# A change to a kernel

A Trainium2 kernel in Tile. Each change is traced through the code before it is run; then its result is given, and at the end why.

## The inputs

From the reference program:

~~~python
D_MODEL = 1024
BATCH = 1
SEQ = 256
DEPTH = 2
DEC_BATCH = 1
DEC_SEQ = 1024
PAST_LEN = 256
GRID_W = 64
N_MIXERS = 2
N_GLA = (DEPTH + 1) // 2
N_ATT = DEPTH // 2
GLA_HEADS = 4
GLA_DK = D_MODEL // 2 // GLA_HEADS
GLA_DV = D_MODEL // GLA_HEADS
GLA_RANK = 16
GLA_TAU = 16.0
GLA_CHUNK = 64
GLA_QD = GLA_HEADS * GLA_DK
GLA_VD = GLA_HEADS * GLA_DV
GLA_IN = 2 * GLA_QD + 2 * GLA_VD
HEAD_DIM = 128
ATT_HEADS = D_MODEL // HEAD_DIM
ATT_KV_HEADS = ATT_HEADS // 4
ATT_QD = ATT_HEADS * HEAD_DIM
ATT_KD = ATT_KV_HEADS * HEAD_DIM
ATT_IN = 2 * ATT_QD + 2 * ATT_KD
Q_BLOCK = 128
ROPE_THETA = 10000.0
EPS = 1e-6
kernel_name = "hybrid_gla_gqa_diffusion_step"
_drawn_inputs = setup_inputs
def setup_inputs(seed: int = 0) -> dict:
    key = jax.random.key(seed)
    ks = jax.random.split(key, 24)
    f32 = jnp.float32
    nrm = lambda k, shape, s: jax.random.normal(k, shape, f32) * s
    return {
        "x_prompt": nrm(ks[0], (BATCH, SEQ, D_MODEL), 1.0),
        "x_sample": nrm(ks[1], (DEC_BATCH, DEC_SEQ, D_MODEL), 1.0),
        "state_gla": nrm(ks[2], (DEC_BATCH, N_GLA, 2, GLA_HEADS, GLA_DK, GLA_DV), 1.0),
        "cache_k": nrm(ks[3], (DEC_BATCH, N_ATT, PAST_LEN, ATT_KV_HEADS, HEAD_DIM), 1.0),
        "cache_v": nrm(ks[4], (DEC_BATCH, N_ATT, PAST_LEN, ATT_KV_HEADS, HEAD_DIM), 1.0),
        "c": nrm(ks[5], (DEC_BATCH, D_MODEL), 1.0),
        "c_ctx": nrm(ks[6], (D_MODEL,), 1.0),
        "norm_g": 1.0 + nrm(ks[7], (DEPTH, D_MODEL), 0.1),
        "w_ada": nrm(ks[8], (DEPTH, D_MODEL, 3 * D_MODEL), 0.5 * D_MODEL ** -0.5),
        "b_ada": nrm(ks[9], (DEPTH, 3 * D_MODEL), 0.02),
        "gla_w_in": nrm(ks[10], (N_GLA, D_MODEL, GLA_IN), D_MODEL ** -0.5),
        "gla_wa1": nrm(ks[11], (N_GLA, 2, D_MODEL, GLA_RANK), D_MODEL ** -0.5),
        "gla_wa2": nrm(ks[12], (N_GLA, 2, GLA_RANK, GLA_QD), GLA_RANK ** -0.5),
        "gla_ba": nrm(ks[13], (N_GLA, 2, GLA_QD), 0.1),
        "gla_onorm": 1.0 + nrm(ks[14], (N_GLA, GLA_DV), 0.1),
        "gla_w_out": nrm(ks[15], (N_GLA, GLA_VD, D_MODEL), GLA_VD ** -0.5),
        "att_w_in": nrm(ks[16], (N_ATT, D_MODEL, ATT_IN), D_MODEL ** -0.5),
        "att_qnorm": 1.0 + nrm(ks[17], (N_ATT, HEAD_DIM), 0.1),
        "att_knorm": 1.0 + nrm(ks[18], (N_ATT, HEAD_DIM), 0.1),
        "att_w_out": nrm(ks[19], (N_ATT, ATT_QD, D_MODEL), ATT_QD ** -0.5),
    }
def setup_inputs(seed=0):
    import zlib
    import numpy as np
    out = dict(_drawn_inputs(seed))
    spreads = {}
    factors = {'state_gla': 8.0, 'cache_k': 8.0, 'cache_v': 8.0, 'gla_onorm': 2.789, 'att_qnorm': 8.0}
    for name, (base, spread) in spreads.items():
        noise = np.random.default_rng([zlib.crc32(name.encode()), seed]).standard_normal(out[name].shape)
        drawn = base * np.exp(spread * noise) if base else spread * noise
        out[name] = __import__('jax').numpy.asarray(drawn.astype(out[name].dtype))
    for name, factor in factors.items():
        out[name] = (out[name] * factor).astype(out[name].dtype)
    return out
~~~

## The kernel

This version passes the check below. Parts that the changes do not touch are left out, as marked.

~~~python
from contextlib import ExitStack, contextmanager
import concourse.bass as bass
import concourse.tile as tile
from concourse import mybir
from concourse._compat import with_exitstack
F16 = mybir.dt.float16
BF16 = mybir.dt.bfloat16
F32 = mybir.dt.float32
I32 = mybir.dt.int32
AF = mybir.ActivationFunctionType
ALU = mybir.AluOpType
AX = mybir.AxisListType
PSUM = bass.MemoryType.PSUM
DRAM = bass.MemoryType.DRAM
P = 128
D = 1024
KT = D // P
TP, TS = 256, 1024
T = TP + TS
NT = T // P
NTP = TP // P
PAST = 256
GH, DK, DV, RANK = 4, 128, 256, 16
GQ, GV = GH * DK, GH * DV
HD, AH, KVH = 128, 8, 2
EPS = 1e-6
CHUNKS = [(256, 512), (768, 512), (0, 256)]
GROUPS = [(2, 4), (6, 4), (0, 2)]
PIECES = (
# ... lines 30 to 32 left out
WO = (30, 32, 36, 38)
PREP = (42, 43, 45, 46)
EARLY = (45, 47)
AHEAD = (3, 5, 7, 9, 13, 15, 17, 19, 21, 23, 25, 27, 29, 31)
OUT = (1, 0, 2, 3, 4)
NEAR = 4
SECOND = 1
LATER = {
# ... lines 41 to 107 left out
ADA = tuple((0, b) for b in (8, 9, 10, 11)) + tuple((1, b) for b in (4, 5, 6, 7, 0, 1, 2, 3, 8, 9, 10, 11))
G_SCALE = 32.0
E14 = 14 << 23
C268 = 268 << 23
TC = {"schedule_with_timeline_sim": True}
LN_EXP_SET = 6
class K:
    def __init__(self, ctx, tc, I, O, dbg=None):
        self.ctx, self.tc, self.nc, self.I, self.O, self.dbg = ctx, tc, tc.nc, I, O, dbg or {}
        self.n, self.held = 0, {}
        self.ahead = {}
    def pool(self, name, bufs=1, space=None, ctx=None, side=None):
        kw = {"reuse_waits": "tile"} if space is None else {"space": space}
        if side:
            kw["side"] = side
        if space == PSUM:
            kw["reuse_waits"] = "tile"
        return (ctx or self.ctx).enter_context(self.tc.tile_pool(name=name, bufs=bufs, **kw))
    def t(self, pool, shape, dt, tag, bufs=None):
        self.n += 1
        kw = {} if bufs is None else {"bufs": bufs}
        return pool.tile(shape, dt, tag=tag, name=f"{tag}_{self.n}", **kw)
    def bank(self, tag, bufs=None):
        if tag in self.held:
            return self.held.pop(tag)
        return self.t(self.ps, [P, 512], F32, tag, 2 if tag == "mm" else bufs)
    @contextmanager
    def later(self, name):
        n = LATER.get(name, 0)
        self.tc.cur_priority += n
        yield
        self.tc.cur_priority -= n
    def placed(self, name, f, *a):
        with self.later(name):
            return f(*a)
    def pow2(self, mx, n=1, cross=True):
        nc, sp = self.nc, self.small
        if cross:
# ... lines 146 to 163 left out
        inv = self.t(sp, [P, n], I32, "p2i", bufs=12)
        nc.vector.tensor_scalar(inv, e, E14, None, ALU.subtract)
        return s.bitcast(F32), inv.bitcast(F32)
    def mulcol(self, a, b, pool, tag, const=None, bufs=None):
        o = self.t(pool, [P, 1], F32, tag, bufs)
        if const is None:
            self.nc.vector.tensor_tensor(o, a, b, ALU.mult)
        else:
            self.nc.vector.tensor_scalar(o, a, b, const, ALU.mult, ALU.mult)
        return o
    def rstd(self, ssq, n, tag):
        nc = self.nc
        w = ssq.shape[1]
        a = self.t(self.sm, [P, w], F32, tag + "a")
        nc.vector.tensor_scalar(a, ssq, 1.0 / n, EPS, ALU.mult, ALU.add)
        r = self.t(self.sm, [P, w], F32, tag)
        nc.gpsimd.tensor_tensor(r, a, self.mhalf[:, 0:w], ALU.pow)
        return r
    def mm3(self, out, lhs, rhs, n=KT):
        for k in range(n):
            lh, ll = lhs(k)
            rh, rl = rhs(k)
            for j, (a, b) in enumerate(((lh, rh), (lh, rl), (ll, rh))):
                self.pe = self.nc.tensor.matmul(out, a, b, start=k == 0 and j == 0, stop=k == n - 1 and j == 2).ins
    def hT(self, k, a, n):
        return self.hT_hi[:, k, a : a + n], self.hT_lo[:, k, a : a + n]
    def wtile(self, place):
        a, b = place if isinstance(place, tuple) else (place, place)
        hi = self.t(self.wp, [P, KT, 512], F16, f"whi{a}")
        lo = self.t(self.wp, [P, KT, 512], F16, f"wlo{b}")
        return hi, lo, [None, None]
    def stage(self, ap):
        st = self.t(self.wst, [P, KT, 256], F32, "wst")
        self.nc.sync.dma_start(st, ap)
        return st
    def scale(self, st):
        nc = self.nc
        mx = self.t(self.small, [P, 4], F32, "wmx")
        for j in range(4):
            nc.vector.tensor_reduce(
                mx[:, j : j + 1], st[:, 2 * j : 2 * j + 2, :], AX.XY, ALU.max, apply_absolute_value=True
            )
        m = self.t(self.small, [P, 1], F32, "wm1")
        nc.vector.tensor_reduce(m, mx, AX.X, ALU.max)
        return self.pow2(m)
# ... lines 209 to 229 left out
    def fill(self, w, j, st):
        nc = self.nc
        s, w[2][j] = self.scale(st)
        h = KT // 4
        for i in range(4):
            a, n = slice(i * h, i * h + h), slice(256 * j, 256 * j + 256)
            hi, lo = w[0][:, a, n], w[1][:, a, n]
            act = nc.scalar.activation(hi, st[:, a, :], AF.Copy, scale=s)
            dve = nc.vector.scalar_tensor_tensor(lo, st[:, a, :], s, hi, ALU.mult, ALU.subtract)
        return act.ins, dve.ins
    def split_ahead(self, name, j, st):
        nc = self.nc
        s, inv = self.scale(st)
# ... lines 243 to 259 left out
    def wload(self, name, place, later=None):
        d, inv = self.ahead.pop(name)
        w = self.wtile(place)[0:2]
        if later is None:
            for j, t in enumerate(w):
                self.nc.sync.dma_start(t, d[:, j])
        else:
            h = KT // 2
            later += [(t[:, a : a + h], d[:, j, a : a + h]) for j, t in enumerate(w) for a in (0, h)]
        return *w, inv
    def logsig(self, x, n, tag="ls"):
        nc = self.nc
        u = self.t(self.ew, [P, n], F32, tag)
        nc.scalar.activation(u, x, AF.Abs)
        nc.scalar.activation(u, u, AF.Exp, scale=-1.0)
        nc.scalar.activation(u, u, AF.Ln, bias=1.0)
        nc.vector.scalar_tensor_tensor(u, x, 0.0, u, ALU.min, ALU.subtract)
        return u
    def silu(self, x, n, tag="ls"):
        nc = self.nc
        u = self.logsig(x, n, tag)
        nc.scalar.activation(u, u, AF.Exp)
        nc.vector.tensor_tensor(x, x, u, ALU.mult)
# ... lines 283 to 297 left out
    def idle_steps(self, n, after):
        t = self.ident.bitcast(F16)
        with self.tc.issue_after(after):
            for _ in range(n):
                last = self.nc.tensor.matmul(self.spare[:, 0:256], t[:, 0:P], t, start=True, stop=True)
        return last.ins
    def mod_rows(self, rows, k0):
        if k0 == 0:
            self.mod_ps = [self.bank("A"), self.bank("kt")]
        for k, r in enumerate(rows, k0):
            for a, ps in enumerate(self.mod_ps):
                for j in range(4):
                    b = D * a + 256 * j
                    self.mod_mm = self.nc.tensor.matmul(
                        ps[32 * j : 32 * j + 32, 0:256], self.cst[:, k, :], r[:, b : b + 256],
                        start=k == 0, stop=k == KT - 1, tile_position=(0, 32 * j), skip_group_check=True,
                    ).ins
# ... lines 315 to 327 left out
    def ada_load(self, l, b, to):
        self.nc.sync.dma_start(to, self.I["w_ada"][ADA.index((l, b))])
        return l, b, to
    def gemv(self, l, b, to):
        nc = self.nc
        ps = self.bank("mm")
        for k in range(KT):
            j = k % 4
            nc.tensor.matmul(
                ps[32 * j : 32 * j + 32, 0:256], self.cst[:, k, :], to[:, k, :],
                start=k < 4, stop=k >= 4, tile_position=(0, 32 * j), skip_group_check=True,
            )
        m = self.t(self.ew, [P, 256], F32, "mod", bufs=1)
        nc.scalar.copy(m, ps[:, 0:256])
        nc.sync.dma_start(self.md_d[l, :, 256 * b : 256 * b + 256], m)
# ... lines 343 to 355 left out
    def mod_sum(self, md, bias, tag):
        nc = self.nc
        n = md.shape[1]
        m = self.t(self.const, [P, n, 2, KT], F32, tag)
        for a in range(n):
            nc.vector.tensor_reduce(m[:, a], md[:, a].rearrange("p j i k -> p i k j"), AX.X, ALU.add)
        nc.vector.tensor_tensor(m, m, bias.unsqueeze(2).to_broadcast([P, n, 2, KT]), ALU.add)
        return m
    def gate_store(self, l, m):
        self.nc.sync.dma_start(self.gt_d[l].rearrange("i (p k) -> p i k", k=KT), m)
    def gate_rows(self, l, md, bias, _):
        self.gate_store(l, self.mod_sum(md, bias, "gm")[:, 0])
    def mod_rows_out(self, l, md, bias, gn):
        m = self.mod_sum(md, bias, "mod1")
        self.gate_store(l, m[:, 2])
        gb = self.t(self.const, [P, 2, 2, KT], F32, "gb1")
        c = self.t(self.const, [P, 1], F32, "invh1")
        s, inv = self.fit(m[:, 0], m[:, 1], gb[:, 0], gn.unsqueeze(1).to_broadcast([P, 2, KT]))
        self.nc.vector.tensor_scalar(gb[:, 1], m[:, 0], s, None, ALU.mult)
        self.nc.vector.tensor_scalar(gb[:, 0], gb[:, 0], s, None, ALU.mult)
        self.nc.vector.tensor_copy(c, inv)
        for j in range(2):
            self.nc.sync.dma_start(self.gb_d[j].rearrange("i (p k) -> p i k", k=KT), gb[:, j])
        self.inv_h1 = c
    def fit(self, sh, sc, g, gn):
        nc, sp = self.nc, self.small
        nc.vector.scalar_tensor_tensor(g, sc, 1.0, gn, ALU.add, ALU.mult)
        m = self.t(sp, [P, 2], F32, "wmx")
        for j, t in enumerate((sh, g)):
            nc.vector.tensor_reduce(m[:, j : j + 1], t, AX.XY, ALU.max, apply_absolute_value=True)
        mx = self.t(sp, [P, 1], F32, "af_m", bufs=1)
        nc.vector.scalar_tensor_tensor(mx, m[:, 1:2], 32.0, m[:, 0:1], ALU.mult, ALU.add)
        return self.pow2(mx)
    def affine(self):
        nc, sp, mod = self.nc, self.const, self.modT
        gb = self.t(sp, [P, 2, 2, KT], F32, "gb0")
        g, sh = (gb[:, j].rearrange("p i k -> p k i") for j in range(2))
        s, inv = self.fit(mod[:, 0:8, :], mod[:, 8:16, :], g, self.gT.unsqueeze(2).to_broadcast([P, KT, 2]))
        nc.vector.tensor_scalar(sh, mod[:, 0:8, :], s, None, ALU.mult)
        nc.vector.tensor_scalar(g, g, s, None, ALU.mult)
        c = self.t(sp, [P, 1], F32, "invh0")
        nc.vector.tensor_copy(c, inv)
        return g, sh, c
    def rows_load(self, i):
        t = self.gb.rearrange("p k n -> p (k n)").bitcast(F32)
        self.gbr = [t[:, D * j : D * j + D] for j in range(2)]
        for j in range(2):
            self.nc.sync.dma_start(self.gbr[j], self.gb_d[j, i : i + 1, :].to_broadcast([P, D]))
    def mod_tile(self, i, x, parts, after=None):
# ... lines 405 to 410 left out
        with ExitStack() as c:
            if after is not None:
                c.enter_context(self.tc.issue_after(after))
            nc.vector.scalar_tensor_tensor(x, x, r, g, ALU.mult, ALU.mult)
            cuts = [slice(512 * j, 512 * j + 512) for j in range(2)]
            for a in cuts:
                nc.vector.tensor_tensor(x[:, a], x[:, a], b[:, a], ALU.add)
# ... lines 418 to 422 left out
    def early_mod(self, i, x, parts):
        self.nc.scalar.dma_start(self.x1_d[i], x)
        self.mod_tile(i, x, parts)
    def normalise(self, xs, junk):
        nc = self.nc
        n = len(xs)
        ssq = self.t(self.sm, [P, n], F32, f"nt_s{n}", bufs=2)
        for j, x in enumerate(xs):
            nc.scalar.activation(junk, x, AF.Square, accum_out=ssq[:, j : j + 1])
        r = self.rstd(ssq, D, f"nt_r{n}")
        for j, x in enumerate(xs):
            last = nc.vector.tensor_scalar(x, x, r[:, j : j + 1], None, ALU.mult)
        return last.ins
    def transpose(self, xs, k, tag):
        ps = self.bank(tag)
        for j, x in enumerate(xs):
            self.nc.tensor.transpose(ps[:, j * P : j * P + P], x[:, k * P : k * P + P], self.ident)
        return ps[:, 0 : len(xs) * P]
    def modulate(self, xT, k, t0, act=False, h=None):
        nc = self.nc
        i = 0 if t0 < NTP else 1
        w = xT.shape[1]
        h = (self.t(self.hw, [P, 512], F32, "h32", bufs=3) if h is None else h)[:, 0:w]
# ... lines 446 to 475 left out
    def gla_tables(self):
        load, I = self.nc.sync.dma_start, self.I
        load(self.sum3, I["k_sum3"])
        load(self.cum, I["k_cum"])
        load(self.mask, I["k_mask"])
        load(self.onorm, I["gla_onorm"].rearrange("l (j p) -> p (l j)", p=P))
    def split_rank(self, w1, w2):
        nc = self.nc
        mx = self.t(self.small, [P, 2], F32, "wmx")
        nc.vector.memset(mx, 0.0)
        nc.vector.tensor_reduce(mx[:, 0:1], w1, AX.XY, ALU.max, apply_absolute_value=True)
        nc.vector.tensor_reduce(mx[0:98, 1:2], w2, AX.XY, ALU.max, apply_absolute_value=True)
        s, inv = self.pow2(mx, 2)
        hi = self.t(self.gcp, [P, KT, 32], F16, "wa1h")
# ... lines 490 to 500 left out
        nc, inv = self.nc, self.inv_rank
# ... lines 502 to 515 left out
    def rank(self, c, t=None):
        nc = self.nc
        a, n = CHUNKS[c]
        hi, lo = self.wa1
        ps = self.bank("mm")
        for k in range(KT):
            hh, hl = self.hT(k, a, n)
            for j, (x, y) in enumerate(((hi, hh), (lo, hh), (hi, hl))):
                nc.tensor.matmul(
                    ps[32 * j : 32 * j + 32, :n], x[:, k, :], y, start=k == 0, stop=k == KT - 1,
                    tile_position=(0, 32 * j), skip_group_check=True,
                )
        t = (self.t(self.hw, [P, 512], F32, "h32", bufs=3) if t is None else t)[0:96, :n]
        nc.scalar.copy(t, ps[0:96, :n])
        return t, a, n
    def rank_sum(self, t, a, n):
        nc = self.nc
        ps = self.bank("mm")
        nc.tensor.matmul(ps[0:96, :n], self.sum3, t, start=True, stop=True)
        r = self.r[0:96, a : a + n]
        nc.scalar.activation(r, ps[0:96, :n], AF.Copy, scale=self.sr[0:96, :])
        nc.vector.scalar_tensor_tensor(r[32:64], ps[32:64, :n], self.sr[32:64, :], r[32:64], ALU.mult, ALU.subtract)
    def qk_piece(self, h, which, c, wq):
        hi, lo, _ = wq
        a, n = CHUNKS[c]
        o = 256 * (h % 2) + 128 * which
        ps = self.bank("mm")
        self.mm3(ps[:, :n], lambda k: (hi[:, k, o : o + P], lo[:, k, o : o + P]), lambda k: self.hT(k, a, n))
        self.qk_out(h, which, c, ps[:, :n])
    def qk_out(self, h, which, c, ps):
        out = self.t(self.qkp, [P, CHUNKS[c][1]], F32, f"{'qk'[which]}{c}")
        self.nc.scalar.activation(out, ps, AF.Copy, scale=self.inv_qk[h][which])
        self.qk[h][which][c] = out
    def qk_pair(self, h, c, wq):
        a, n = CHUNKS[c]
        banks = [self.bank("mm") for _ in range(2)]
        for k in range(KT):
            hh, hl = self.hT(k, a, n)
            for which, ps in enumerate(banks):
                o = 256 * (h % 2) + 128 * which
                wh, wl = (t[:, k, o : o + P] for t in wq[0:2])
                for j, (x, y) in enumerate(((wh, hh), (wl, hh), (wh, hl))):
                    self.nc.tensor.matmul(ps[:, :n], x, y, start=k == 0 and j == 0, stop=k == KT - 1 and j == 2)
        for which, ps in enumerate(banks):
            self.qk_out(h, which, c, ps[:, :n])
    def tok_proj(self, i, w, ps):
        hi, lo = w[0:2]
        self.mm3(ps, lambda k: self.hT(k, i * P, P), lambda k: (hi[:, k, :], lo[:, k, :]))
        return ps
    def pieces(self, ps, lhs, segs, b, n):
        o = 0
        for hi, lo, w in segs:
            l, r = max(b, o), min(b + n, o + w)
            if l < r:
                self.mm3(
                    ps[:, l - b : r - b], lhs, lambda k: (hi[:, k, l - o : r - o], lo[:, k, l - o : r - o])
                )
            o += w
    def value_gate(self, h, i, w):
        a, b = 0 if h < GH else DV, 2 * DV if h > 0 else DV
        ps = self.bank("mm")
        with self.later("vg"):
            self.tok_proj(i, [t[:, :, a:b] for t in w[0:2]], ps[:, a:b])
        if h < GH:
            v = self.t(self.tl, [P, DV], F32, "v", bufs=3)
            self.nc.scalar.activation(v, ps[:, 0:DV], AF.Copy, scale=self.inv_v[h])
            self.v[h][i] = v
        if h > 0:
            x = self.t(self.ew, [P, DV], F32, "gx", bufs=3)
            self.nc.scalar.activation(x, ps[:, DV:], AF.Copy, scale=self.inv_g[h - 1])
            with self.later("silu"):
                self.silu(x, DV)
            return x
    def qkcol(self, h, which, i):
        for c, (a, n) in enumerate(CHUNKS):
            if a <= i * P < a + n:
                return self.qk[h][which][c][:, i * P - a : i * P - a + P]
    def decay(self, h, i):
        nc = self.nc
        z = self.bank("z")[:, 0 : 2 * DK]
        with self.later("z"):
            nc.tensor.matmul(
                z.rearrange("p (d k) -> p d k", d=2), self.r[:, i * P : i * P + P],
                self.wa2[:, :, h * DK : h * DK + DK], start=True, stop=True,
            )
        u = self.t(self.ew, [P, 2 * DK], F32, "ls")
        nc.scalar.activation(u, z, AF.Abs, scale=self.inv_z)
        nc.scalar.activation(u, u, AF.Exp, scale=-1.0)
        nc.scalar.activation(u, u, AF.Ln, bias=1.0)
        g = self.t(self.ew, [P, 2 * DK], F32, "g")
        nc.vector.tensor_scalar(g, z, self.ninv_z, 0.0, ALU.mult, ALU.max)
        nc.vector.scalar_tensor_tensor(g, u, G_SCALE, g, ALU.mult, ALU.add)
        hi = self.t(self.tl, [P, 2, DK], F16, "ghi", bufs=4)
        lo = self.t(self.tl, [P, 2, DK], F16, "glo", bufs=4)
        hf, lf = (t.rearrange("p d k -> p (d k)") for t in (hi, lo))
        nc.gpsimd.tensor_scalar(hf, g, 1.0, 1.0, ALU.mult, ALU.mult)
        nc.vector.tensor_tensor(lf, g, hf, ALU.subtract)
        return hi, lo
    def decayed(self, h, i, g):
        nc = self.nc
        cs = self.bank("cs")[:, 0:260].rearrange("p (d k) -> p d k", d=2)
        with self.later("cs"):
            for d in range(2):
                for j in range(2):
                    nc.tensor.matmul(cs[:, d, :], g[j][:, d, :], self.cum[:, d, :], start=j == 0, stop=j == 1)
        en = self.t(self.ew, [P, 2, P], F32, "en")
        nc.scalar.activation(en, cs[:, :, 0:P], AF.Exp, scale=-1.0)
        ep = self.t(self.ew, [P, 2, 130], F32, "ep")
        nc.scalar.activation(ep, cs, AF.Exp)
        q, k = self.qkcol(h, 0, i), self.qkcol(h, 1, i)
        self.mark = nc.vector.tensor_tensor(en, en, k.unsqueeze(1).to_broadcast([P, 2, P]), ALU.mult).ins
        qe = self.t(self.tl, [P, 2, P], F32, "qe", bufs=NT + 1)
        nc.vector.tensor_tensor(qe, ep[:, :, 0:P], q.unsqueeze(1).to_broadcast([P, 2, P]), ALU.mult)
        eb = self.t(self.tl, [P, 2, 2], F32, "eb", bufs=NT + 2)
        nc.gpsimd.tensor_copy(eb, ep[:, :, P : P + 2])
        return {"qe": qe, "ke": en, "eb": eb}
    def intra(self, i, st):
        nc = self.nc
        ke, qe = st["ke"], st["qe"]
        kt, ap = (
            t.rearrange("p (d k) -> p d k", d=2)
            for b in (self.bank("kt"),)
            for t in (b[:, 0 : 2 * P], b[:, 2 * P :])
        )
        with self.later("kt"):
            for d in range(2):
                nc.tensor.transpose(kt[:, d, :], ke[:, d, :], self.ident)
        with self.later("A"):
            for d in range(2):
                nc.tensor.matmul(ap[:, d, :], ke[:, d, :], qe[:, d, :], start=True, stop=True)
        ks = self.t(self.ew, [P, 2, P], F32, "ks")
        with self.later("ks"):
            nc.vector.tensor_copy(ks, kt)
        am = self.am[self.ia % len(self.am)]
        self.ia += 1
        at = self.t(self.tl, [P, P], F32, "at", bufs=2)
        with self.later("at"):
            nc.vector.copy_predicated(am, self.mask, ap)
            nc.gpsimd.tensor_tensor(at, am[:, 0, :], am[:, 1, :], ALU.add)
        st["at"], st["ks"] = at, ks
    def outer(self, h, i, a, st, prev, last):
        nc = self.nc
        c = 1 - a
        ub = self.bank("U").rearrange("p (d k) -> p d k", d=2)
        v, ks = self.v[h][i], st["ks"]
        needa = i < NTP or not last
        if needa:
            with self.later("Ua"):
                nc.tensor.matmul(ub[:, a, :], ks[:, a, :], v, start=True, stop=True)
        st["u"] = None
        if i < NTP or prev is not None:
            with self.later("Uc"):
                nc.tensor.matmul(ub[:, c, :], ks[:, c, :], v, start=True, stop=True)
            st["u"] = self.t(self.tl, [P, DV], F32, f"u{i}")
            with self.later("u"):
                nc.scalar.copy(st["u"], ub[:, c, :])
        st["S"], st["W"] = self.scan(h, i, a, prev, ub[:, a, :] if needa else None, st["eb"], "a")
    def scan(self, h, i, d, prev, u, eb, tag):
        nc = self.nc
        if prev is None and i < NTP:
            if u is None:
                return None, None
            w = self.t(self.ew, [P, DV], F32, "W" + tag)
            nc.vector.tensor_copy(w, u)
            return None, w
        s = self.t(self.tl, [P, DV], F32, "S" + tag, bufs=2)
        if prev is None:
            s0 = self.t(self.ew, [P, DV], F32, "s0", bufs=1)
            nc.sync.dma_start(s0, self.I["state_gla"][0, 0, d, h])
            nc.gpsimd.tensor_scalar(s, s0, eb[:, d, 0:1], 1.0, ALU.mult, ALU.mult)
        else:
            nc.gpsimd.tensor_scalar(s, prev["W"], prev["eb"][:, d, 1:2], eb[:, d, 0:1], ALU.mult, ALU.mult)
# ... lines 688 to 692 left out
    def final_state(self, h, d, st):
        o = self.t(self.ew, [P, DV], F32, "s0", bufs=1)
        self.nc.vector.tensor_scalar(o, st["W"], st["eb"][:, d, 1:2], None, ALU.mult)
        self.nc.sync.dma_start(self.O[2][0, 0, d, h], o)
    def local(self, h, i, a, st):
        nc = self.nc
        o = self.bank("A")[:, 0:DV]
        terms = [(st["at"], self.v[h][i])]
        if st["S"] is not None:
            terms.append((st["qe"][:, a, :], st["S"]))
        with self.later("local"):
            for j, (x, y) in enumerate(terms):
                nc.tensor.matmul(o, x, y, start=j == 0, stop=j == len(terms) - 1)
        st["oa"] = self.t(self.tl, [P, DV], F32, f"oa{i}")
        with self.later("oa"):
            nc.scalar.copy(st["oa"], o)
    def combine(self, h, i, c, st, prev):
# ... lines 710 to 712 left out
        if sc is not None:
            o = self.bank("o" if h < GH - 1 else ("o", "U", "z", "cs")[self.io % 4])[:, 0:DV]
            self.io += 1
            with self.later("o"):
                nc.tensor.matmul(o, st["qe"][:, c, :], sc, start=True, stop=True)
            og = self.t(self.ew, [P, DV], F32, "og", bufs=3)
            add = nc.vector.tensor_tensor(og, o, st["oa"], ALU.add).ins
# ... lines 720 to 725 left out
    def gated(self, h, i, og, r, g):
        nc = self.nc
        nc.vector.scalar_tensor_tensor(g, og, r, g, ALU.mult, ALU.mult)
        nc.sync.dma_start(self.og_d[i, :, h * DV : h * DV + DV], g)
    def load_qk(self, w, h):
        st = self.t(self.wst, [P, KT, 256], F32, "wst")
        self.nc.sync.dma_start(st, self.I["gla_w_in"][h])
        return self.fill, w, h % 2, st
    def fold_qk(self, h, w):
        self.inv_qk[h] = [
            self.mulcol(self.inv_h, w[2][h % 2], self.gcp, f"iqk{h % 2}{j}", [DK ** -0.5, 1.0][j]) for j in range(2)
        ]
    def load_v(self, w, h):
        return self.fill, w, 0, self.stage(self.I["gla_w_in"][GH + h])
    def load_g(self, w, h):
        return self.fill, w, 1, self.stage(self.I["gla_w_in"][2 * GH + h])
    def gla_init(self):
        self.qk = [[[None] * 3, [None] * 3] for _ in range(GH)]
        self.inv_qk = [None] * GH
        self.inv_v, self.inv_g = [None] * GH, [None] * GH
        self.v = [[None] * NT for _ in range(GH)]
        self.jobs = []
    def gla(self, wq, w, filler):
        asc = list(range(NTP, NT)) + list(range(NTP))
        orders = [asc if h % 2 == 0 else asc[::-1] for h in range(GH + 1)]
        st = [[None] * NT for _ in range(GH)]
        g, x = {}, {}
        ws = {0: w}
        def ahead_decay(slot):
            h, n = divmod(slot, NT)
            if h < GH:
                g[slot] = self.decay(h, orders[h][n])
        def ahead_decayed(slot):
            h, n = divmod(slot, NT)
            if h < GH:
                i = orders[h][n]
                st[h][i] = self.decayed(h, i, g.pop(slot))
        def ahead_gate(slot):
            h, n = divmod(slot, NT)
            if h > GH:
                return
            if n == 0:
                if h < GH:
                    self.inv_v[h] = self.mulcol(self.inv_h, ws[h][2][0], self.gcp, f"inv_v{h % 2}")
                if h > 0:
                    self.inv_g[h - 1] = self.mulcol(self.inv_h, ws[h][2][1], self.gcp, f"inv_g{h % 2}")
            x[slot] = self.value_gate(h, orders[h][n], ws[h])
        for n in range(3):
            ahead_decay(n)
        ahead_decayed(0)
        ahead_gate(0)
        for h in range(GH + 1):
            order = orders[h]
            a, ends = (0, (NT - 1, NTP - 1)) if h % 2 == 0 else (1, (NTP, 0))
            starts = (NTP, 0) if h % 2 == 0 else (NT - 1, NTP - 1)
            prev = cprev = None
            last = "9" if h == GH else ""
            for n, i in enumerate(order):
                slot = h * NT + n
                if i in starts:
                    prev = cprev = None
                old = st[h - 1][i] if h > 0 else None
                if h < GH:
                    s = st[h][i]
                    with self.later("intra"):
                        self.intra(i, s)
                with self.later("decayed"):
                    ahead_decayed(slot + 1)
                with self.later("decay"):
                    ahead_decay(slot + 3)
                pieces = PIECES[h % 2].get(n, ()) if h < GH - 1 else ()
                if n == 8:
                    with self.later("pieces8"):
                        for j, c in pieces:
                            self.qk_piece(h + 1, j, c, wq)
                with self.later("gate" + last):
                    ahead_gate(slot + 1)
                if h > 0:
                    with self.later("combine" + last):
                        og, r, cprev = self.combine(h - 1, i, a, old, cprev)
                    with self.later("gated" + last):
                        self.gated(h - 1, i, og, r, x.pop(slot))
                    if i < NTP and i in ends:
                        self.final_state(h - 1, a, cprev)
                with self.tc.issue_after(self.mark), self.later("jobs" + last):
                    while self.jobs:
                        run(self.jobs.pop(0))
                with self.later("filler" + last):
                    filler(slot)
                if h < GH:
# ... lines 816 to 818 left out
                    with self.later("loc"):
                        self.local(h, i, a, s)
                    if i < NTP and i in ends:
                        self.final_state(h, a, prev)
                if n == 4 and h < GH:
# ... lines 824 to 838 left out
    def gate_load(self, l):
        gt = self.t(self.wst, [P, KT, 256], F32, "wst").rearrange("p (i k) n -> p i (k n)", i=2)
        for i in range(2):
            self.nc.sync.dma_start(gt[:, i, :], self.gt_d[l, i : i + 1, :].to_broadcast([P, D]))
        return gt
    def residual(self, i, lhs, wo, inv, x, banks=None, cuts=(512, 512), out=None):
        nc = self.nc
        g = self.gt[:, 0 if i < NTP else 1, :]
        sc = self.t(self.small, [P, 4], F32, "rsc", bufs=2)
        nc.vector.tensor_scalar(sc, self.iw, inv, None, ALU.mult)
        b = 0
        for j, n in enumerate(cuts):
            ps = (banks[j] if banks else self.bank("y", 4))[:, 0:n]
            self.pieces(ps, lhs, wo, b, n)
            a = slice(b, b + n)
            for c in range(b, b + n, 256):
                t = ps[:, c - b : c - b + 256]
                nc.vector.scalar_tensor_tensor(
                    t, t, sc[:, c // 256 : c // 256 + 1], g[:, c : c + 256], ALU.mult, ALU.mult
                )
            last = nc.vector.tensor_tensor(x[:, a], ps, x[:, a], ALU.add).ins
            if out is not None:
                nc.scalar.dma_start(out[:, a], x[:, a])
            b += n
        return last
    def out_load(self, i, og=None, parts=None):
        if og is None:
            og = self.og[:, i % 2]
            t = self.t(self.xp, [P, 2 * D], F16, "oghl", bufs=2)
            parts = t[:, 0:D], t[:, D:]
        self.nc.sync.dma_start(og, self.og_d[i])
        return i, og, parts
    def out_prep(self, i, og, parts):
        nc = self.nc
        mx = self.t(self.small, [P, 1], F32, "wm1")
        nc.vector.tensor_reduce(mx, og, AX.X, ALU.max, apply_absolute_value=True)
        s, inv = self.pow2(mx, cross=False)
        hi, lo = parts
        nc.scalar.activation(hi, og, AF.Copy, scale=s)
        self.last = nc.vector.scalar_tensor_tensor(lo, og, s, hi, ALU.mult, ALU.subtract).ins
        to = [t[:, :, i * P : i * P + P] for t in (self.hT_hi, self.hT_lo)]
        nc.sync.dma_start_transpose(to[0], hi)
        self.tr = nc.sync.dma_start_transpose(to[1], lo).ins
        return *to, inv
    def gla_out(self, wo, early, n0):
        nc = self.nc
        order = [2, 3, 4, 5, 6, 7, 8, 9, 0, 1]
# ... lines 886 to 888 left out
        half = self.t(self.xp, [P, 2, KT, 256], F16, "wkv")
        xs, rows = {}, {}
        def load(n):
            if n < NT:
                xs[n] = self.t(self.xp, [P, D], F32, "xr", bufs=4)
                (nc.gpsimd if n < n0 + 2 else nc.sync).dma_start(xs[n], xrow(self.I, order[n]))
        load(n0)
        load(n0 + 1)
# ... lines 897 to 899 left out
        for n in range(n0, NT):
            i = order[n]
            if n == NT - 1:
# ... lines 903 to 909 left out
                with self.later("x.qr"):
                    self.query_rest()
            hT, lT, inv = prep.pop(i)
            x = xs.pop(n)
            with self.later("x.res"):
                last = self.residual(i, lambda k: (hT[:, k, :], lT[:, k, :]), wo, inv, x)
            nc.scalar.dma_start(self.x1_d[i], x)
            self.last = last
# ... lines 918 to 964 left out
    def head_rms(self, x):
        nc = self.nc
        n = x.shape[1]
        ssq = self.t(self.sm, [P, n], F32, "hssq")
        junk = self.t(self.hw, [P, HD], F32, "hjunk", bufs=1)
        for j in range(n):
            nc.scalar.activation(junk, x[:, j, :], AF.Square, accum_out=ssq[:, j : j + 1])
        return self.rstd(ssq, HD, "hrs")
    def head_norm(self, x, g, out):
        nc = self.nc
        r = self.head_rms(x)
        for j in range(x.shape[1]):
            nc.vector.scalar_tensor_tensor(out[:, j, :], x[:, j, :], r[:, j : j + 1], g, ALU.mult, ALU.mult)
    def rope(self, x, i):
        nc = self.nc
        n = x.shape[1]
        t = self.t(self.hw, [P, n, HD], F32, "rope", bufs=1)
        sn = self.ropet[:, 1, i - NTP, :].rearrange("p (s w f) -> p s w f", s=2, w=2)
        xv = x.rearrange("p h (s w f) -> p h s w f", s=2, w=2)
        tv = t.rearrange("p h (s w f) -> p h s w f", s=2, w=2)
        for w in range(2):
            for h in range(n):
                nc.gpsimd.tensor_tensor(tv[:, h, :, w, :], xv[:, h, :, 1 - w, :], sn[:, :, w, :], ALU.mult)
        c = self.ropet[:, 0, i - NTP, :].unsqueeze(1).to_broadcast([P, n, HD])
        nc.vector.tensor_tensor(x, x, c, ALU.mult)
        nc.vector.tensor_tensor(x, x, t, ALU.add)
    def fold_rope(self, g):
        nc = self.nc
        c = self.ropet[:, 0]
        nc.vector.tensor_tensor(c, c, g.unsqueeze(1).to_broadcast([P, TS // P, HD]), ALU.mult)
        sn = self.ropet[:, 1].rearrange("p t (s w f) -> p t s w f", s=2, w=2)
        gv = g.rearrange("p (s w f) -> p s w f", s=2, w=2)
        for w in range(2):
            for s in range(2):
                u = sn[:, :, s, w, :]
                v = gv[:, s, 1 - w, :].unsqueeze(1).to_broadcast([P, TS // P, HD // 4])
                nc.vector.tensor_tensor(u, u, v, ALU.mult)
    def split_transpose(self, x, s, to, r=None):
# ... lines 1003 to 1007 left out
        if r is not None:
            for j in range(x.shape[1]):
                a, f = slice(j * HD, j * HD + HD), r[:, j : j + 1]
                nc.scalar.activation(hi[:, a], xf[:, a], AF.Copy, scale=f)
                nc.vector.scalar_tensor_tensor(lo[:, a], xf[:, a], f, hi[:, a], ALU.mult, ALU.subtract)
# ... lines 1013 to 1019 left out
    def att_load(self):
        nc, I, ap = self.nc, self.I, self.ap
        self.ropet = self.t(ap, [P, 2, TS // P, HD], F32, "ropet")
        self.qn = self.t(ap, [P, HD], F32, "qn")
        nc.gpsimd.dma_start(self.qn, I["att_qnorm"].to_broadcast([P, HD]))
        self.kn = self.t(ap, [P, HD], F32, "kn")
        nc.gpsimd.dma_start(self.kn, I["att_knorm"].to_broadcast([P, HD]))
        c = self.t(self.wst, [P, KT, 256], F32, "wst").rearrange("p k n -> p (k n)")
        ck, cv = (c[:, 512 * j : 512 * j + 512].rearrange("p (t h d) -> p t h d", t=2, h=2) for j in range(2))
        nc.sync.dma_start(ck, I["cache_k"][0, 0].rearrange("(t p) h d -> p t h d", p=P))
        nc.sync.dma_start(cv, I["cache_v"][0, 0].rearrange("(t p) h d -> p t h d", p=P))
        return ck, cv
# ... lines 1032 to 1042 left out
        s, inv = self.pow2(m, 4)
# ... lines 1044 to 1094 left out
    def queries(self, i, wq, inv):
        nc = self.nc
        x = self.t(self.hw, [P, 4, HD], F32, "hx4")
        ps = self.tok_proj(i, wq, self.bank("mm"))
        for j in range(2):
            nc.scalar.activation(
                x[:, 2 * j : 2 * j + 2, :].rearrange("p h d -> p (h d)"), ps[:, 256 * j : 256 * j + 256],
                AF.Copy, scale=inv[j],
            )
        self.iq += 1
        return i, x, self.qT[:, self.iq % 4]
# ... lines 1106 to 1118 left out
    def scores(self, h, c, j, q, PT):
# ... lines 1120 to 1123 left out
        S = (self.S0 or self.t(self.ps, [P, 1536], F32, "S"))[:, 0:nk]
# ... lines 1125 to 1143 left out
    def rest(self, after=None):
# ... lines 1145 to 1164 left out
    def gateT(self, h, c, w, inv):
        hi, lo, _ = w
        g0 = (h % 4) * HD
        ps = self.bank("mm")[:, 0:256]
        self.mm3(ps, lambda k: (hi[:, k, g0 : g0 + HD], lo[:, k, g0 : g0 + HD]), lambda k: self.hT(k, 256 * c, 256))
        x = self.t(self.ew, [P, 256], F32, "gx")
        self.nc.scalar.activation(x, ps, AF.Copy, scale=inv[h % 4 // 2])
        self.silu(x, 256)
        return x
# ... lines 1174 to 1186 left out
    def load_w(self, name, place, later=None):
        w = self.wload(name, place, later)
        return w, [self.mulcol(self.inv_h, w[2][j], self.ap, f"inv_{name}{j}") for j in range(2)]
    def query_start(self):
        self.folded = False
        d, inv = self.ahead["q0"]
# ... lines 1193 to 1202 left out
    def query_low(self):
        self.fold_rope(self.qn)
        self.folded = True
        d, inv = self.ahead.pop("q0")
        lo = self.t(self.wp, [P, KT, 512], F16, "wlo0")
        self.nc.sync.dma_start(lo, d[:, 1])
        self.wq = [((self.q0, lo, inv), self.wq[0][1])]
        self.wg = [self.load_w("g0", (0, 2))]
    def query(self):
        if self.todo:
            p, c, j = self.todo.pop(0)
            t = self.queries(2 * c + j, *self.wq[p])
            self.half.append(t)
            self.q[(p, c, j)] = t[2]
            self.queries_out(t, 0)
    def query_rest(self):
        if self.half:
            self.queries_out(self.half.pop(), 1)
    def attention(self, wo, wk):
# ... lines 1222 to 1225 left out
        for n, (p, c) in enumerate(self.steps):
# ... lines 1227 to 1234 left out
            for e in range(4):
# ... lines 1236 to 1239 left out
                PT = self.t(self.sp, [P, 20, 256], F16, "PT", bufs=3)
# ... lines 1241 to 1284 left out
    def out2_load(self, c):
        og = self.t(self.wst, [P, AH, 256], F32, "wst")
        self.nc.sync.dma_start(og, self.og2_d[c])
        return og
    def out2_prep(self, og, parts):
# ... lines 1290 to 1292 left out
        for j in range(2):
            nc.vector.tensor_reduce(
                mx[:, j : j + 1], og[:, 4 * j : 4 * j + 4], AX.XY, ALU.max, apply_absolute_value=True
            )
        m = self.t(self.small, [P, 1], F32, "wm1")
        nc.vector.tensor_tensor(m, mx[:, 0:1], mx[:, 1:2], ALU.max)
        s, inv = self.pow2(m)
# ... lines 1300 to 1304 left out
        return hi, lo, inv
    def out_tile(self, c, j, x, wo, cuts=(512, 512), apart=True):
        hi, lo, inv = self.prep
        i, a = 2 * c + j, slice(j * P, j * P + P)
        self.nc.sync.dma_start(x, self.x1_d[i])
        if apart:
            banks = [self.bank("y", 6) for _ in cuts]
        else:
            banks = [self.bank("mm") for _ in cuts]
        o = self.O[0][0, i * P : i * P + P, :] if i < NTP else self.O[1][0, (i - NTP) * P : (i - NTP) * P + P, :]
        self.residual(i, lambda k: (hi[:, k, a], lo[:, k, a]), wo, inv, x, banks, cuts, o)
    def att_out(self, wo):
        w = self.wtile((2, 0))
        for n, c in enumerate(OUT):
            if n + 1 < 5:
                nxt = self.out2_prep(self.out2_load(OUT[n + 1]), [t[:, :, 256 * (n % 2) : 256 * (n % 2) + 256] for t in w[0:2]])
            for j in range(n == 0, 2):
                x = self.t(self.xp, [P, D], F32, "xr")
                self.out_tile(c, j, x, wo, (512, 256, 256) if (n, j) == (4, 1) else (512, 512))
            self.prep = nxt
def run(job):
    return job[0](*job[1:])
@with_exitstack
def emit(ctx, tc, I, O, dbg=None, stop=None):
# ... lines 1329 to 1356 left out
    with ExitStack() as c:
# ... lines 1358 to 1361 left out
        k.ps = k.pool("ps2", 1, PSUM, c)
        k.held = {t: k.bank(t) for t in ("z", "cs", "o", "U")}
        k.p2_bank = "o"
        banks = ("z", "cs", "A", "kt", "U", "o")
        k.gla_init()
        with ExitStack() as c1:
# ... lines 1368 to 1376 left out
            def group(gi):
                xs = []
                for j in range(GROUPS[gi][1]):
                    x = k.t(k.p1, [P, D], F32, "x", bufs=4)
                    load(x, xrow(I, GROUPS[gi][0] + j))
                    xs.append(x)
                return xs
            xs = group(0)
            wq = k.wtile(0)
            qk = k.load_qk(wq, 0)
            to = []
            for t in (*k.wtile(1)[0:2], *k.wtile(2)[0:2], k.hT_hi, k.hT_hi, k.hT_lo, k.hT_lo):
# ... lines 1389 to 1391 left out
                for b in ((0, 2 * D),) if n < KT - 1 else ((0, D), (D, 2 * D)):
                    load(t[:, slice(*b)], I["w_ada0"][n, :, slice(*b)])
                to.append(t)
            w = k.gla_consts()
            k.cond_vectors(rows)
            junk = k.t(k.p1, [P, D], F16, "junk")
            last = k.normalise(xs, junk)
            xT = k.t(k.p1, [P, KT, 512], F32, "xT")
            for kk in range(KT):
                nc.vector.tensor_copy(xT[:, kk, :], k.transpose(xs, kk, ("z", "mm")[kk % 2]))
            k.mod_rows(to[0:NEAR], 0)
            with tc.issue_after(last):
# ... lines 1404 to 1408 left out
            vf = k.load_v(wv, 0)
            k.spare = k.bank("U")
            step = cross
            for n in range(NEAR, KT):
# ... lines 1413 to 1453 left out
        queue = list(ADA)
        wo, gm, prep, held, xs = [], [], [], [], []
        def prompt(slot):
            h = [late[1][:, 512 * j : 512 * j + 512] for j in range(4)]
            if slot == 0:
                for kk in range(KT):
                    k.modulate(k.transpose(zs, kk, ("o", "U")[kk % 2]), kk, GROUPS[2][0], h=h[kk % 4])
            elif slot < 3:
                k.qk_piece(0, slot - 1, 2, wq)
            else:
                k.rank_sum(*k.rank(2, h[0]))
        def filler(slot):
# ... lines 1466 to 1480 left out
            if cols and slot in AHEAD:
                with tc.issue_after(first):
                    name, j, ap = cols.pop(0)
                    k.jobs.append((k.split_ahead, name, j, k.stage(ap)))
            if slot in WO:
                b = WO.index(slot)
                if b == 0:
                    k.w0 = k.wtile(0)
                if b < 2:
                    t = [t[:, :, 256 * b : 256 * b + 256] for t in k.w0[0:2]]
                elif b == 2:
                    t = [t[:, :, 0:256] for t in k.nw[0:2]]
                else:
                    t = k.t(k.ada, [P, KT, 256], F32, "wada").rearrange("p k n -> p (k n)").bitcast(F16)
                    t = t.rearrange("p (j k n) -> p j k n", j=2, k=KT)
                    t = [t[:, 0], t[:, 1]]
                wo.append([*t, None])
                st = k.stage(I["gla_w_out"][b])
                k.jobs.append((k.placed, f"wo{b}", k.fill_out, wo[-1], st))
            if slot == 40:
                k.gt = k.gate_load(0)
                k.iw = k.t(k.const, [P, 4], F32, "iw")
                for b, t in enumerate(wo):
                    nc.vector.tensor_copy(k.iw[:, b : b + 1], t[2])
                wo[:] = [(*k.w0[0:2], 512)] + [(hi, lo, 256) for hi, lo, _ in wo[2:]]
                t, k.gb = k.wtile(2)[0:2]
                t = t.rearrange("p k n -> p (k n)").bitcast(F32)
                for n in range(2):
                    xs.append(t[:, D * n : D * n + D])
                    load(xs[n], xrow(I, NTP + n))
                k.rows_load(1)
            if slot in PREP:
                n = PREP.index(slot)
                a = k.t(k.wst, [P, KT, 256], F32, "wst").rearrange("p k n -> p (k n)")[:, 0:D]
                b = [k.t(k.qkp, [P, 512], F32, f"{j}{n % 2}").bitcast(F16) for j in "qk"]
                to = k.out_load(NTP + n, a, b)
                k.jobs.append((lambda *a: prep.append(k.placed("eprep", k.out_prep, *a)), *to))
            if slot in EARLY:
                n = EARLY.index(slot)
                hT, lT, inv = prep[n]
                with k.later("eres"):
                    k.residual(
                        NTP + n, lambda j: (hT[:, j, :], lT[:, j, :]), wo, inv, xs[n], [k.bank("A"), k.bank("kt")]
                    )
                t = k.t(k.spl, [P, 2, KT // 2, 256], F16, "split").rearrange("p j k n -> p j (k n)")
                k.jobs.append((k.placed, "emod", k.early_mod, NTP + n, xs[n], (t[:, 0], t[:, 1])))
        k.gla(wq, wv, filler)
    if "og" in k.dbg:
        load(k.dbg["og"], k.og_d)
    if stop == "og":
        return
    with ExitStack() as ca:
        k.ap = k.pool("ap", ctx=ca, side="right")
        with ExitStack() as c:
            k.sm = k.pool("sm3", bufs=4, ctx=c)
            k.xp = k.pool("x3", ctx=c)
            k.hw = k.pool("hw3", bufs=2, ctx=c)
            k.ps = k.pool("ps3", 2, PSUM, c)
            k.held = {t: k.bank(t, n) for t, n in (("kv", 2), ("mm", 2), ("y", 4))}
            k.p2_bank = "kv"
            wk = k.gla_out(wo, prep, len(xs))
        over.close()
        if "x1" in k.dbg:
            load(k.dbg["x1"], k.x1_d)
        if stop == "x1":
            return
        wo = []
        k.p2_bank = "mm"
        with ExitStack() as c:
            k.ps = k.pool("ps4", 2, PSUM, c)
            k.sp = k.pool("sp", bufs=2, ctx=c)
            k.hw = k.pool("hw4", bufs=2, ctx=c)
            k.ew = k.pool("ew4", bufs=2, ctx=c)
            k.sm = k.pool("sm4", bufs=4, ctx=c)
            k.attention(wo, wk)
        with ExitStack() as c:
            k.ps = k.pool("ps5", 2, PSUM, c)
            k.held = {"y": k.bank("y", 6)}
            k.xp = k.pool("x5", bufs=2, ctx=c)
            k.sm = k.pool("sm5", bufs=4, ctx=c)
            k.att_out(wo)
def xrow(I, i):
    if i < NTP:
        return I["x_prompt"][0, i * P : i * P + P, :]
    return I["x_sample"][0, (i - NTP) * P : (i - NTP) * P + P, :]
_INS = [
    "x_prompt", "x_sample", "state_gla", "cache_k", "cache_v", "c", "c_ctx", "norm_g", "w_ada", "b_ada",
# ... lines 1568 to 1570 left out
_OUTS = [
# ... lines 1572 to 1574 left out
def _constants():
# ... lines 1576 to 1596 left out
    sum3 = np.tile(np.eye(32, dtype=f32), (3, 3))
# ... lines 1598 to 1612 left out
    def blocks(cols):
        return np.stack([c.reshape(KT, P, 256).transpose(1, 0, 2) for c in cols])
# ... lines 1615 to 1628 left out
def kernel(**inputs):
# ... lines 1630 to 1639 left out
    for name, a in given.items():
        arrays[f"in_{name}"] = a
        ins[name] = nc.dram_tensor(f"in_{name}", a.shape, _mybir.dt.from_np(a.dtype), kind="ExternalInput").ap()
    for i, (shape, dtype) in enumerate(_OUTS):
        outs.append(nc.dram_tensor(f"out_{i}", shape, _mybir.dt.from_np(_np.dtype(dtype)), kind="ExternalOutput").ap())
# ... lines 1645 to 1649 left out
~~~

## The check

Each version is built for the chip and then run in the instruction-level simulator with its race detector on. The run must end, and the outputs must be finite and agree with the reference within bounds. A version can fail by a data race, a semaphore race, a deadlock, NaN or inf, wrong values, a read of memory that it has not written, or a refusal by the build. The simulator fills memory that was never written with NaN and refuses most reads of bytes that still belong to an earlier tile. Tile gives a tile its slot at its first write; tiles of one tag take their slots in the order in which the code first writes them, while other ready work may be reordered; a deadlock over slots is found when the kernel is built.

## Change 1, to the kernel above

~~~diff
--- before.py
+++ after.py
@@ -641,8 +641,16 @@
             for d in range(2):
                 nc.tensor.transpose(kt[:, d, :], ke[:, d, :], self.ident)
         with self.later("A"):
+            h = P // 2
             for d in range(2):
-                nc.tensor.matmul(ap[:, d, :], ke[:, d, :], qe[:, d, :], start=True, stop=True)
+                b = slice(h - h * d, P - h * d)
+                nc.tensor.matmul(ap[:, d, b], ke[:, d, :], qe[:, d, b], start=True, stop=True, skip_group_check=True)
+            for d in range(2):
+                b = slice(h * d, h * d + h)
+                nc.tensor.matmul(
+                    ap[b, d, b], ke[:, d, b], qe[:, d, b], start=True, stop=True,
+                    tile_position=(0, h * d), skip_group_check=True,
+                )
         ks = self.t(self.ew, [P, 2, P], F32, "ks")
         with self.later("ks"):
             nc.vector.tensor_copy(ks, kt)
~~~

### Trace

1. The single hunk, in `intra`, under `later("A")`.
- The full matmul `ap[:, d, :]` becomes `ap[:, d, b]` with `b = slice(h - h*d, P - h*d)`, `h = 64`, moving operand `qe[:, d, b]`.
- A second loop adds `ap[b, d, b]` with `b = slice(h*d, h*d + h)`, stationary `ke[:, d, b]`, `tile_position=(0, h*d)`.
- Bank: tag "kt"; `kt` is columns 0:256, `ap` is columns 256:512. No pool, tag or semaphore changes.

2. Indices by hand. `ap[j, d, i]` has key token j on the partition and query token i on the column.
- Loop 1, d=0: partitions 0:128, ap columns 64:128 (bank 320:384).
- Loop 1, d=1: partitions 0:128, ap columns 0:64 (bank 384:448).
- Loop 2, d=0: partitions 0:64, ap columns 0:64 (bank 256:320).
- Loop 2, d=1: partitions 64:128, ap columns 64:128 (bank 448:512).
Two blocks are no longer written: d=0 partitions 64:128 × bank 256:320, and d=1 partitions 0:64 × bank 448:512. These numbers are the same for every slot, 0 to 39.

3. Are the written blocks right? Each element is `sum_k ke[k,d,j]*qe[k,d,i]` with K=128 in one matmul. In loop 2 the stationary columns `b` match output partitions `b`, and the moving columns `b` match output columns `b`. The values equal the old ones.

4. Written-bits. All four matmuls have `start=True, stop=True`. The Trainium skill, "PSUM — Partial Sum Buffer", states that a first matmul clears bits and not data, and then overwrites its own output. Nothing here accumulates, so `kt` and earlier blocks survive. No other group in this bank is open here, since each `bank("kt")` user gets its own tile and ends its groups in it.

5. Legality. d=1 of loop 2: operands start at SBUF partition 0, output at PSUM partition 64, position (0, 64). The Trainium skill, "TensorE: Matmul & The Clock Gate", requires the position to match those start partitions, and it does. d=0 gives (0, 0). fp32, N=64, inside one bank. All four use row tile 0, so the warning on different row tiles in one bank does not arise. The neighbouring transposes write columns 0:256, disjoint bytes.

6. Are the skipped blocks needed numerically? They are j≥64, i<64 for d=0 and j<64, i≥64 for d=1. A forward causal mask keeps j≤i and a backward one j≥i, so both blocks would be masked out. `scan` starts d=0 ascending (`a = 0` with `asc`), which agrees with that direction. `k_mask` is built in `_constants`, whose lines are left out; its values are not confirmed.

7. Who reads `ap`? `nc.vector.copy_predicated(am, self.mask, ap)` is unchanged, and its source pattern is the whole [128, 2, 128] view, skipped blocks included. The mask selects what lands in `am`; it does not narrow the operand's access pattern. So the instruction names 2 × 64 × 64 elements that this tile never wrote.

8. What do those bytes hold? The "kt" tag sits in `ps2` with one slot, and it is absent from `k.held`, so every `bank("kt")` makes a new tile on the same bank. `mod_rows` takes one first and writes `ps[.., 0:256]` only. `banks` also lists "kt" for the partly omitted preamble, where `transpose` of four tiles fills 512 columns. At slot 0 the skipped bytes are therefore either never written (NaN fill) or an earlier tile's. From slot 1 on no `intra` tile writes them, yet the read still covers them. The `residual` calls at slots 45 and 47 come after the last `intra`.

9. Does a line close this? The transposes of the new tile cover columns 0:256 only, and no memset of `ap` is added. A tile gets its slot at first write, but the check's rule speaks of bytes that still belong to an earlier tile. If the preamble wrote columns 256:512, the read at slot 0 is such a read. If it did not, the read is of unwritten memory; the NaN would be dropped where the mask is zero, and the check still lists that read as a failure. The Trainium skill does not say whether masked-out source elements count as read in the simulator.

10. Ordering. The readers `tensor_copy(ks, kt)` and `copy_predicated` are on the same tile as the four matmuls, and Tile tracks engine pairs per bank. No wait was removed with the old matmul, as its replacements carry the same operands.

11. Weighing. Values, flags and tile positions hold. The one fault is the full-view read in `copy_predicated` over two blocks the tile never writes, present on every schedule from slot 0. A pass needs the simulator to ignore masked source bytes, which no printed line secures. The forecast is a refused read of unwritten or stale PSUM at the first `intra`.

Verdict before the run: it reads memory that it has not written, or goes out of bounds (chance of passing: 33 in 100).

### Result

The version read memory that it had not written, or went out of bounds.

~~~text
RuntimeError: Attempt to read data for psum tensor kt_178_876 (id: 39) accessed memory that's potentially conflicting with
  - kt_125_615 (line 129, id: 23)
~~~

## Why change 1 failed

Another version passed the same check. Against the failing version:

~~~diff
--- before.py
+++ after.py
@@ -634,7 +634,7 @@
         ke, qe = st["ke"], st["qe"]
         kt, ap = (
             t.rearrange("p (d k) -> p d k", d=2)
-            for b in (self.bank("kt"),)
+            for b in (self.kt,)
             for t in (b[:, 0 : 2 * P], b[:, 2 * P :])
         )
         with self.later("kt"):
@@ -778,6 +778,10 @@
                 if h > 0:
                     self.inv_g[h - 1] = self.mulcol(self.inv_h, ws[h][2][1], self.gcp, f"inv_g{h % 2}")
             x[slot] = self.value_gate(h, orders[h][n], ws[h])
+        self.kt = self.bank("kt")
+        ap, h = self.kt[:, 2 * P :], P // 2
+        self.nc.vector.memset(ap[h:P, 0:h], 0.0)
+        self.nc.vector.memset(ap[0:h, P + h :], 0.0)
         for n in range(3):
             ahead_decay(n)
         ahead_decayed(0)
@@ -1528,7 +1532,7 @@
                 hT, lT, inv = prep[n]
                 with k.later("eres"):
                     k.residual(
-                        NTP + n, lambda j: (hT[:, j, :], lT[:, j, :]), wo, inv, xs[n], [k.bank("A"), k.bank("kt")]
+                        NTP + n, lambda j: (hT[:, j, :], lT[:, j, :]), wo, inv, xs[n], [k.bank("A"), k.kt]
                     )
                 t = k.t(k.spl, [P, 2, KT // 2, 256], F16, "split").rearrange("p j k n -> p j (k n)")
                 k.jobs.append((k.placed, "emod", k.early_mod, NTP + n, xs[n], (t[:, 0], t[:, 1])))
~~~

After change 1 the four matmuls in `intra` skip two 64 × 64 blocks of `ap`: partitions 64:128 × bank columns 256:320, and partitions 0:64 × columns 448:512. `copy_predicated(am, self.mask, ap)` still names the whole view, and each `self.bank("kt")` makes a new tile on the same bank, so those bytes keep an earlier owner. The message says this: a read of `kt_178_876` conflicts with `kt_125_615`. It names no instruction, so `copy_predicated` is the likely reader, since the transposes fully write what `tensor_copy(ks, kt)` reads. The deciding rule is the check's: most reads of bytes that still belong to an earlier tile are refused, and here the mask did not exempt them. In the passing kernel `matmul(ap[:, d, :], ...)` rewrote all 256 columns per tile.

In the repair, `self.kt = self.bank("kt")` takes one tile in `gla`, two `memset` calls write exactly the skipped blocks, and `intra` uses `self.kt`. Those bytes then belong to the tile that is read, which cures the stale read. The values of `k_mask` are not printed; if they drop both blocks, stale data never reaches `am` and only the checker objects. A chip is not run.

The trace in hindsight. The forecast was right. Step 7 found the full-view read over the two skipped blocks; step 9 tied it to the check's rule. The message all but settles step 9's doubt: the simulator likely counts masked-out source bytes as read, and it names an earlier "kt" tile as owner rather than never-written memory. Step 6 rested on the left-out `k_mask`; that the other version passes with zeros there fits its guess without showing the mask. Step 8 rested on left-out preamble lines for the earlier writer, which the message does not identify beyond `kt_125_615`. The message gives no slot, so step 11's "from slot 0" is likely, not shown.

To carry over. When a change narrows the matmul writes into a PSUM tile that is taken anew on each trip, compare the written blocks with the full access pattern of every reader, a masked `copy_predicated` included. Bytes the tile did not write itself are refused by the check even where a mask is meant to drop them.
